# Order of the weight loads and projection uses in the second half of the z phase (row blocks 2 and 3: v/forget, k, q and the SGU pair)

A Trainium2 kernel in Tile, reviewed for correctness before it was run.

## The reference

~~~python
import math
import jax, jax.numpy as jnp
from jax import lax
import numpy as np
D_MODEL = 1024
BATCH = 1
SEQ = 2048
DEPTH = 1
N_MIXERS = 4
MIXER_WIDTH = D_MODEL // 4
D_MIX = N_MIXERS * MIXER_WIDTH
SGU_HEADS = 4
SGU_CHUNK = 128
S5_GROUP = 16
S5_GROUPS = MIXER_WIDTH // S5_GROUP
S5_STATE = 64
S5_DT_MIN = 1e-3
S5_DT_MAX = 1e-1
LRU_HEADS = 4
LRU_CONV = 4
LRU_C = 8.0
FOX_HEADS = 4
FOX_HEAD_DIM = MIXER_WIDTH // FOX_HEADS
ATTN_BLOCK = 128
D_FF = 4 * D_MODEL
RMS_EPS = 1e-6
D_IN_PROJ = 8 * MIXER_WIDTH + FOX_HEADS
kernel_name = "hybrid_parallel_heads_sgu_s5_rglru_fox"
def rms_norm(x, g):
    xf = x.astype(jnp.float32)
    y = xf * lax.rsqrt(jnp.mean(jnp.square(xf), axis=-1, keepdims=True) + RMS_EPS)
    return (y * g.astype(jnp.float32)).astype(x.dtype)
def group_rms_norm(y, g):
    bsz, seq, _ = y.shape
    yf = y.astype(jnp.float32).reshape(bsz, seq, N_MIXERS, MIXER_WIDTH)
    yf = yf * lax.rsqrt(jnp.mean(jnp.square(yf), axis=-1, keepdims=True) + RMS_EPS)
    return (yf.reshape(bsz, seq, D_MIX) * g.astype(jnp.float32)).astype(y.dtype)
def _linear_combine(e1, e2):
    a1, b1 = e1
    a2, b2 = e2
    return a1 * a2, a2 * b1 + b2
def _complex_linear_combine(e1, e2):
    a1r, a1i, b1r, b1i = e1
    a2r, a2i, b2r, b2i = e2
    ar = a2r * a1r - a2i * a1i
    ai = a2r * a1i + a2i * a1r
    br = a2r * b1r - a2i * b1i + b2r
    bi = a2r * b1i + a2i * b1r + b2i
    return ar, ai, br, bi
def sgu_mixer(u, v, norm_g, w_s, b_s):
    bsz, seq, _ = u.shape
    u = jax.nn.gelu(u)
    v = rms_norm(jax.nn.gelu(v), norm_g)
    mask = jnp.tril(jnp.ones((SGU_CHUNK, SGU_CHUNK), w_s.dtype))
    vh = v.reshape(bsz, seq // SGU_CHUNK, SGU_CHUNK, SGU_HEADS, MIXER_WIDTH // SGU_HEADS)
    mixed = jnp.einsum('hts,bcshd->bcthd', w_s * mask, vh) + b_s.T[None, None, :, :, None]
    return u * mixed.reshape(bsz, seq, MIXER_WIDTH)
def s5_mixer(u, lam_re, lam_im, log_dt, b_re, b_im, c_re, c_im, d, glu_w, glu_b):
    bsz, seq, _ = u.shape
    f32 = jnp.float32
    uf = u.astype(f32)
    lam_re = lam_re.astype(f32)
    lam_im = lam_im.astype(f32)
    dt = jnp.exp(log_dt.astype(f32))[:, None]
    mag = jnp.exp(lam_re * dt)
    abar_re = mag * jnp.cos(lam_im * dt)
    abar_im = mag * jnp.sin(lam_im * dt)
    denom = jnp.square(lam_re) + jnp.square(lam_im)
    num_re = abar_re - 1.0
    num_im = abar_im
    fac_re = (num_re * lam_re + num_im * lam_im) / denom
    fac_im = (num_im * lam_re - num_re * lam_im) / denom
    b_re = b_re.astype(f32)
    b_im = b_im.astype(f32)
    bbar_re = fac_re[..., None] * b_re - fac_im[..., None] * b_im
    bbar_im = fac_re[..., None] * b_im + fac_im[..., None] * b_re
    ug = uf.reshape(bsz, seq, S5_GROUPS, S5_GROUP)
    bu_re = jnp.einsum('blgh,gph->blgp', ug, bbar_re)
    bu_im = jnp.einsum('blgh,gph->blgp', ug, bbar_im)
    a_re = jnp.broadcast_to(abar_re, bu_re.shape)
    a_im = jnp.broadcast_to(abar_im, bu_im.shape)
    _, _, s_re, s_im = lax.associative_scan(
        _complex_linear_combine, (a_re, a_im, bu_re, bu_im), axis=1)
    y = (jnp.einsum('blgp,ghp->blgh', s_re, c_re.astype(f32))
         - jnp.einsum('blgp,ghp->blgh', s_im, c_im.astype(f32)))
    y = y.reshape(bsz, seq, MIXER_WIDTH) + d.astype(f32) * uf
    y = jax.nn.gelu(y)
    y = y * jax.nn.sigmoid(y @ glu_w.astype(f32) + glu_b.astype(f32))
    return y.astype(u.dtype)
def causal_depthwise_conv(x, w, b):
    out = lax.conv_general_dilated(
        x, w[:, None, :], window_strides=(1,), padding=[(LRU_CONV - 1, 0)],
        dimension_numbers=('NWC', 'WIO', 'NWC'), feature_group_count=x.shape[-1])
    return out + b
def rglru_mixer(x, gate, conv_w, conv_b, wa, ba, wx, bx, lam):
    bsz, seq, _ = x.shape
    f32 = jnp.float32
    xc = causal_depthwise_conv(x, conv_w, conv_b)
    xh = xc.reshape(bsz, seq, LRU_HEADS, MIXER_WIDTH // LRU_HEADS)
    r = jax.nn.sigmoid(jnp.einsum('blhi,hij->blhj', xh, wa) + ba).reshape(bsz, seq, MIXER_WIDTH)
    i = jax.nn.sigmoid(jnp.einsum('blhi,hij->blhj', xh, wx) + bx).reshape(bsz, seq, MIXER_WIDTH)
    log_a = -LRU_C * r.astype(f32) * jax.nn.softplus(-lam.astype(f32))
    a = jnp.exp(log_a)
    b = jnp.sqrt(-jnp.expm1(2.0 * log_a)) * (i * xc).astype(f32)
    _, h = lax.associative_scan(_linear_combine, (a, b), axis=1)
    return h.astype(x.dtype) * jax.nn.gelu(gate)
def forgetting_attention(q, k, v, log_f):
    bsz, seq, n_heads, hd = q.shape
    c = jnp.cumsum(log_f, axis=1).transpose(0, 2, 1)
    scale = hd ** -0.5
    neg = jnp.finfo(jnp.float32).min
    out_blocks = []
    for blk in range(seq // ATTN_BLOCK):
        q0, q1 = blk * ATTN_BLOCK, (blk + 1) * ATTN_BLOCK
        s = jnp.einsum('bqhd,bkhd->bhqk', q[:, q0:q1], k[:, :q1],
                       preferred_element_type=jnp.float32) * scale
        s = s + c[:, :, q0:q1, None] - c[:, :, None, :q1]
        q_pos = jnp.arange(q0, q1)[:, None]
        k_pos = jnp.arange(q1)[None, :]
        s = jnp.where(k_pos <= q_pos, s, neg)
        p = jax.nn.softmax(s, axis=-1).astype(v.dtype)
        out_blocks.append(jnp.einsum('bhqk,bkhd->bqhd', p, v[:, :q1]))
    return jnp.concatenate(out_blocks, axis=1)
def fox_mixer(q, k, v, f_logit, b_f):
    bsz, seq, _ = q.shape
    shp = (bsz, seq, FOX_HEADS, FOX_HEAD_DIM)
    log_f = jax.nn.log_sigmoid((f_logit + b_f).astype(jnp.float32))
    o = forgetting_attention(q.reshape(shp), k.reshape(shp), v.reshape(shp), log_f)
    return o.reshape(bsz, seq, MIXER_WIDTH)
def setup_inputs(seed: int = 0) -> dict:
    key = jax.random.key(seed)
    ks = iter(jax.random.split(key, 40))
    f32 = jnp.float32
    def nrm(shape, scale):
        return jax.random.normal(next(ks), shape, f32) * scale
    def gain(shape):
        return 1.0 + 0.02 * jax.random.normal(next(ks), shape, f32)
    L = DEPTH
    W = MIXER_WIDTH
    hd_lru = W // LRU_HEADS
    x = jax.random.normal(next(ks), (BATCH, SEQ, D_MODEL), f32)
    norm1_g = gain((L, D_MODEL))
    w_in = nrm((L, D_MODEL, D_IN_PROJ), D_MODEL ** -0.5)
    sgu_norm_g = gain((L, W))
    sgu_w = nrm((L, SGU_HEADS, SGU_CHUNK, SGU_CHUNK), SGU_CHUNK ** -0.5)
    sgu_b = 1.0 + 0.1 * jax.random.normal(next(ks), (L, SGU_HEADS, SGU_CHUNK), f32)
    s5_lambda_re = -0.5 + 0.01 * jax.random.normal(next(ks), (L, S5_GROUPS, S5_STATE), f32)
    s5_lambda_im = (jnp.pi * jnp.arange(S5_STATE, dtype=f32))[None, None, :] \
        + 0.01 * jax.random.normal(next(ks), (L, S5_GROUPS, S5_STATE), f32)
    s5_log_dt = jax.random.uniform(next(ks), (L, S5_GROUPS), f32,
                                   minval=math.log(S5_DT_MIN), maxval=math.log(S5_DT_MAX))
    s5_b_re = nrm((L, S5_GROUPS, S5_STATE, S5_GROUP), (2.0 * S5_GROUP) ** -0.5)
    s5_b_im = nrm((L, S5_GROUPS, S5_STATE, S5_GROUP), (2.0 * S5_GROUP) ** -0.5)
    s5_c_re = nrm((L, S5_GROUPS, S5_GROUP, S5_STATE), (2.0 * S5_STATE) ** -0.5)
    s5_c_im = nrm((L, S5_GROUPS, S5_GROUP, S5_STATE), (2.0 * S5_STATE) ** -0.5)
    s5_d = nrm((L, W), 0.5)
    s5_glu_w = nrm((L, W, W), W ** -0.5)
    s5_glu_b = nrm((L, W), 0.01)
    lru_conv_w = nrm((L, LRU_CONV, W), LRU_CONV ** -0.5)
    lru_conv_b = nrm((L, W), 0.01)
    lru_wa = nrm((L, LRU_HEADS, hd_lru, hd_lru), hd_lru ** -0.5)
    lru_ba = nrm((L, LRU_HEADS, hd_lru), 0.01)
    lru_wx = nrm((L, LRU_HEADS, hd_lru, hd_lru), hd_lru ** -0.5)
    lru_bx = nrm((L, LRU_HEADS, hd_lru), 0.01)
    a_pow = jax.random.uniform(next(ks), (L, W), f32, minval=0.9, maxval=0.999)
    sig = a_pow ** (1.0 / LRU_C)
    lru_lambda = jnp.log(sig) - jnp.log1p(-sig)
    fox_fgate_b = 2.0 + 0.1 * jax.random.normal(next(ks), (L, FOX_HEADS), f32)
    mix_norm_g = gain((L, D_MIX))
    w_out = nrm((L, D_MIX, D_MODEL), D_MIX ** -0.5)
    norm2_g = gain((L, D_MODEL))
    w_mlp_in = nrm((L, D_MODEL, D_FF), D_MODEL ** -0.5)
    w_mlp_out = nrm((L, D_FF, D_MODEL), D_FF ** -0.5)
    final_g = gain((D_MODEL,))
    return {
        "x": x, "norm1_g": norm1_g, "w_in": w_in,
        "sgu_norm_g": sgu_norm_g, "sgu_w": sgu_w, "sgu_b": sgu_b,
        "s5_lambda_re": s5_lambda_re, "s5_lambda_im": s5_lambda_im, "s5_log_dt": s5_log_dt,
        "s5_b_re": s5_b_re, "s5_b_im": s5_b_im, "s5_c_re": s5_c_re, "s5_c_im": s5_c_im,
        "s5_d": s5_d, "s5_glu_w": s5_glu_w, "s5_glu_b": s5_glu_b,
        "lru_conv_w": lru_conv_w, "lru_conv_b": lru_conv_b, "lru_wa": lru_wa, "lru_ba": lru_ba,
        "lru_wx": lru_wx, "lru_bx": lru_bx, "lru_lambda": lru_lambda,
        "fox_fgate_b": fox_fgate_b,
        "mix_norm_g": mix_norm_g, "w_out": w_out, "norm2_g": norm2_g,
        "w_mlp_in": w_mlp_in, "w_mlp_out": w_mlp_out, "final_g": final_g,
    }
def reference(x, norm1_g, w_in, sgu_norm_g, sgu_w, sgu_b,
              s5_lambda_re, s5_lambda_im, s5_log_dt, s5_b_re, s5_b_im, s5_c_re, s5_c_im,
              s5_d, s5_glu_w, s5_glu_b,
              lru_conv_w, lru_conv_b, lru_wa, lru_ba, lru_wx, lru_bx, lru_lambda,
              fox_fgate_b, mix_norm_g, w_out, norm2_g, w_mlp_in, w_mlp_out, final_g):
    split_points = [MIXER_WIDTH * i for i in range(1, 9)]
    for l in range(DEPTH):
        h = rms_norm(x, norm1_g[l])
        z = h @ w_in[l]
        a_u, a_v, b_in, c_x, c_gate, d_q, d_k, d_v, d_f = jnp.split(z, split_points, axis=-1)
        y_a = sgu_mixer(a_u, a_v, sgu_norm_g[l], sgu_w[l], sgu_b[l])
        y_b = s5_mixer(b_in, s5_lambda_re[l], s5_lambda_im[l], s5_log_dt[l],
                       s5_b_re[l], s5_b_im[l], s5_c_re[l], s5_c_im[l],
                       s5_d[l], s5_glu_w[l], s5_glu_b[l])
        y_c = rglru_mixer(c_x, c_gate, lru_conv_w[l], lru_conv_b[l],
                          lru_wa[l], lru_ba[l], lru_wx[l], lru_bx[l], lru_lambda[l])
        y_d = fox_mixer(d_q, d_k, d_v, d_f, fox_fgate_b[l])
        y = jnp.concatenate([y_a, y_b, y_c, y_d], axis=-1)
        y = group_rms_norm(y, mix_norm_g[l])
        x = x + y @ w_out[l]
        h = rms_norm(x, norm2_g[l])
        x = x + jnp.square(jax.nn.relu(h @ w_mlp_in[l])) @ w_mlp_out[l]
    return rms_norm(x, final_g)
_first_inputs = setup_inputs
def setup_inputs(seed=0):
    import zlib
    import numpy as np
    out = dict(_first_inputs(seed))
    spreads = {}
    factors = {}
    for name, (base, spread) in spreads.items():
        noise = np.random.default_rng([zlib.crc32(name.encode()), seed]).standard_normal(out[name].shape)
        drawn = base * np.exp(spread * noise) if base else spread * noise
        out[name] = __import__('jax').numpy.asarray(drawn.astype(out[name].dtype))
    for name, factor in factors.items():
        out[name] = (out[name] * factor).astype(out[name].dtype)
    return out
_narrow_inputs = setup_inputs
def setup_inputs(seed=0):
    out = dict(_narrow_inputs(seed))
    wider = {'norm1_g': 3.0,
     'sgu_norm_g': 12.0,
     's5_lambda_re': 12.0,
     's5_glu_b': 12.0,
     'lru_ba': 12.0,
     'lru_bx': 12.0,
     'fox_fgate_b': 6.32,
     'mix_norm_g': 4.24,
     'norm2_g': 4.17,
     'final_g': 3.3}
    for name, times in wider.items():
        mean = out[name].mean()
        out[name] = (mean + times * (out[name] - mean)).astype(out[name].dtype)
    return out
_drawn_inputs = setup_inputs
def setup_inputs(seed=0):
    import zlib
    import numpy as np
    out = dict(_drawn_inputs(seed))
    spreads = {}
    factors = {'s5_lambda_re': 200.0,
     's5_glu_b': 2.756,
     'lru_ba': 5.301,
     'lru_bx': 3.875,
     's5_lambda_im': 31.008,
     's5_log_dt': 31.872,
     's5_b_re': 41.576,
     's5_b_im': 42.24,
     's5_c_re': 41.752,
     's5_c_im': 42.712}
    for name, (base, spread) in spreads.items():
        noise = np.random.default_rng([zlib.crc32(name.encode()), seed]).standard_normal(out[name].shape)
        drawn = base * np.exp(spread * noise) if base else spread * noise
        out[name] = __import__('jax').numpy.asarray(drawn.astype(out[name].dtype))
    for name, factor in factors.items():
        out[name] = (out[name] * factor).astype(out[name].dtype)
    return out
~~~

## The kernel before

This version passed the check below.

Parts that the change does not touch are left out, as marked.

~~~python
from contextlib import ExitStack
import concourse.bass as bass
import concourse.tile as tile
from concourse import mybir
F32 = mybir.dt.float32
F32R = mybir.dt.float32r
BF16 = mybir.dt.bfloat16
I32 = mybir.dt.int32
AF = mybir.ActivationFunctionType
ALU = mybir.AluOpType
AX = mybir.AxisListType
PSUM = bass.MemoryType.PSUM
DRAM = bass.MemoryType.DRAM
ADD, SUB, MUL, MAX = ALU.add, ALU.subtract, ALU.mult, ALU.max
EPS = 1e-6
SP, ACT, DVE, POOL = (getattr(mybir.EngineType, n) for n in ("SP", "Activation", "DVE", "Pool"))
def rsqrt_(nc, pool, out, ss, inv_n, nm, eng=None):
    shp = list(ss.shape)
    m = pool.tile(shp, F32, tag=nm + "m", name=nm + "m")
    y = pool.tile(shp, F32, tag=nm + "y", name=nm + "y")
    t = pool.tile(shp, F32, tag=nm + "t", name=nm + "t")
    v = nc.vector
# ... lines 23 to 47 left out
def transpose_split(nc, ps, ident, h_tiles, g_col, hiT, loT, ncol=8):
    for k in range(ncol):
        pt = ps.tile([128, 512], F32, tag="tp", name="tp")
# ... lines 51 to 56 left out
class Small:
    def __init__(self, nc, pool, shape, nm):
        self.nc, self.pool, self.shape, self.nm, self.n = nc, pool, list(shape), nm, 0
    def t(self, dt=F32):
        self.n += 1
        nm = f"{self.nm}{self.n}"
        return self.pool.tile(self.shape, dt, tag=nm, name=nm)
# ... lines 64 to 78 left out
    def exp(self, x):
        MAGIC = 12582912.0
# ... lines 81 to 106 left out
    def cos_sin(self, th):
        MAGIC = 12582912.0
# ... lines 109 to 113 left out
        PI = 3.1415925
# ... lines 115 to 140 left out
def row_bcast(nc, pool, src, n, nm):
    t = pool.tile([128, n], F32, tag=nm, name=nm)
    nc.sync.dma_start(out=t, in_=src.partition_broadcast(128))
    return t
def col(nc, pool, src, n, nm):
    t = pool.tile([128, n], F32, tag=nm, name=nm)
# ... lines 147 to 187 left out
class Banks:
    def use(self, pool, tag):
        self.pool, self.tag = pool, tag
    def tile(self, shape, dt, tag, name):
        return self.pool.tile(shape, dt, tag=self.tag, name=name)
RSETUP, RSTAGE = 0.25, 1.3
NRAW = 3
G0 = (1, 1, 1, 1)
R0, R1 = 1.2, 1.3
LF = 6.5
IDLE = ("c0", "c1", "xc0", "xc1", "sq")
QA, QS = (SP,), ()
AFTER = (mybir.EngineType.DVE,)
LC1, LC2, LA2, LA3 = 6.0, 21.0, 6.0, 9.0
def z_phase(tc, cst, A, S, T, ck, right, s5ps, setup, rows, stage, forget):
    nc = tc.nc
    D = 1024
    NQ = T // 512
    NH = NQ // 2
    MMT = 1 / 2.4e3
    ident = cst["ident"]
    with ExitStack() as es:
        mine = ExitStack()
        P = lambda n, b, **k: es.enter_context(tc.tile_pool(name=n, bufs=b, reuse_waits="tile", **k))
        R = lambda n, b, **k: mine.enter_context(tc.tile_pool(name=n, bufs=b, reuse_waits="tile", side="right", **k))
# ... lines 213 to 222 left out
        xp = early.enter_context(tc.tile_pool(name="z_x", bufs=4, reuse_waits="tile", side="right"))
        ps_z = P("z_psz", 4, space=PSUM)
        ps_m = P("z_psm", 4, space=PSUM)
        s5ps.use(ps_m, "m")
        g1 = col(nc, one, A["norm1_g"][0], 8, "g1")
        K = {}
        def consts_c():
            cw = one.tile([128, 4, 2], F32, tag="cw", name="cw")
# ... lines 231 to 239 left out
            s2 = one.tile([128, 2], F32, tag="s2", name="s2")
            sp = Small(nc, one, [128, 2], "lsp").softplus_neg(lam)
            nc.vector.tensor_scalar(out=s2, in0=sp, scalar1=-2.0, scalar2=None, op0=MUL)
            wg = one.tile([128, 2, 2, 128], F32, tag="wg", name="wg")
# ... lines 244 to 249 left out
        def consts_a():
            K["sg_g"] = row_bcast(nc, one, A["sgu_norm_g"][0], 256, "sgg")
            wsr = mp.tile([128, 4, 128], F32, tag="c1", name="wsr")
            nc.sync.dma_start(out=wsr, in_=A["sgu_w"][0].rearrange("h t s -> t h s"))
            bsT = one.tile([128, 4], F32, tag="bsT", name="bsT")
# ... lines 255 to 257 left out
        def consts_a2(wsr):
            wsT = one.tile([128, 4, 128], F32, tag="wsT", name="wsT")
            wps = ps_m.tile([128, 4, 128], F32, tag="m", name="wps")
# ... lines 261 to 267 left out
        W = 256
        COLS = dict(cx=[(3 * W, 256)], gb=[(4 * W, 256), (2 * W, 256)], vf=[(7 * W, 260)], k=[(6 * W, 256)],
                    q=[(5 * W, 256)], uv=[(0, 512)])
        def quiet(fn, engines):
            with ExitStack() as e:
                for eng in engines:
                    e.enter_context(behind(tc, eng))
                return fn()
        def load(nm, shared=False, after=None):
            return quiet(lambda: load_(nm, shared), AFTER if after is None else after)
        def load_(nm, shared):
# ... lines 279 to 281 left out
            for i, k0 in enumerate(range(0, 8, kper)):
                wh = wp.tile([128, kper, n], F32R, tag="wh", name="wh")
                wl = wp.tile([128, kper, n], F32R, tag="wl", name="wl")
                if shared and i < len(IDLE):
                    raw = mp.tile([128, 512], F32, tag=IDLE[i], name="raw0")[:, 0:n].rearrange("p (k f) -> p k f", k=1)
                elif rp:
                    raw = rp[0].tile([128, kper, n], F32, tag="raw", name="raw")
                else:
                    if i % 2 == 0:
                        two = st.tile([128, 2, 512], F32, tag="gg", name="raws")
# ... lines 292 to 309 left out
        def prep(qi, groups=(4,)):
            hl = hp.tile([128, 2, 8, 512], F32R, tag="hl", name="hl")
            hTs[qi] = hl[:, 0], hl[:, 1]
            hi, lo = hTs[qi]
            ss = sm.tile([128, 4], F32, tag="ss", name="ss")
            rs = sm.tile([128, 4], F32, tag="rs", name="rs")
            for n, batch in enumerate(groups):
                j0 = sum(groups[:n])
                xs = {}
                for j in range(j0, j0 + batch):
                    xt = xp.tile([128, D], F32, tag="x", name="x")
                    nc.sync.dma_start(out=xt, in_=A["x"][0, qi * 512 + j * 128:qi * 512 + (j + 1) * 128, :])
                    jk = mp.tile([128, D], BF16, tag="jk", name="jk")
# ... lines 323 to 331 left out
                for j in range(j0, j0 + batch):
                    sl = slice(j * 128, (j + 1) * 128)
                    for k0 in (0, 4):
                        pt = ps_m.tile([128, 4, 128], F32, tag="m", name="tp")
# ... lines 336 to 342 left out
        def mm_tok(hT, j, ws):
            n = ws[0][0].shape[-1]
            pz = ps_z.tile([128, n], F32, tag="z", name="z")
# ... lines 346 to 354 left out
        def mm_ch(hT, b, ws):
            pz = ps_z.tile([128, 512], F32, tag="z", name="z")
# ... lines 357 to 365 left out
        def conv(qi, b, pz):
            cx = mp.tile([128, 3 + 512], F32, tag="cx", name="cx")
# ... lines 368 to 372 left out
            tail = sm.tile([128, 3], F32, tag=f"ct{b}", name=f"ct{b}")
            nc.gpsimd.tensor_copy(out=tail, in_=cx[:, 512:515])
            state["cx", b] = tail
            xc = mp.tile([128, 512], F32, tag=f"xc{b}", name=f"xc{b}")
# ... lines 377 to 382 left out
        def mix_c1(qi, b, xc):
            gs = []
            for gi, bias in ((0, K["ba"]), (1, K["bx"])):
                pg = ps_m.tile([128, 512], F32, tag="m", name="pg")
                nc.tensor.matmul(pg, lhsT=K["wg"][:, gi, b, :], rhs=xc, start=True, stop=True)
                g = mp.tile([128, 512], F32, tag=f"c{gi}", name=f"c{gi}")
# ... lines 389 to 394 left out
            rc = mp.tile([128, 3 + 512], F32, tag="cx", name="rc")[:, 0:512]
            nc.gpsimd.tensor_scalar(out=rc, in0=r, scalar1=-1.0, scalar2=1.0, op0=MUL, op1=ADD)
            nc.vector.reciprocal(out=rc, in_=rc)
            sq = mp.tile([128, 512], F32, tag="sq", name="sq")
# ... lines 399 to 403 left out
            h = mp.tile([128, 512], F32, tag=f"xc{b}", name=f"h{b}")
            init = 0.0 if qi == 0 else state["h", b]
            nc.vector.tensor_tensor_scan(out=h, data0=a, data1=sq, initial=init, op0=MUL, op1=ADD)
            ht = sm.tile([128, 1], F32, tag=f"ht{b}", name=f"ht{b}")
# ... lines 408 to 410 left out
        def scale_rows(qi, c0, y, nm):
            ss = sm.tile([128, 4], F32, tag=nm + "ss", name=nm + "ss")
            rs = sm.tile([128, 4], F32, tag=nm + "rs", name=nm + "rs")
            for j in range(4):
                jk = mpa.tile([128, 256], BF16, tag="jka", name="jka")
# ... lines 416 to 421 left out
        def mix_c2(qi, gg, j):
            hs = state["hs", qi]
            ph = ps_m.tile([128, 256], F32, tag="m", name="ph")
# ... lines 425 to 429 left out
        def mix_a2(qi, uvs, h):
            y = uvs[:, :, 0:256]
            pm = ps_m.tile([128, 4, 64], F32, tag="m", name="pm")
            nc.tensor.matmul(pm, lhsT=K["wsT"][:, h, :], rhs=uvs[:, :, 256 + h * 64:320 + h * 64], start=True, stop=True)
            nc.vector.scalar_tensor_tensor(out=y[:, :, h * 64:(h + 1) * 64], in0=pm, scalar=K["bsT"][:, h:h + 1],
                                           in1=uvs[:, :, h * 64:(h + 1) * 64], op0=ADD, op1=MUL)
            if h == 3:
                scale_rows(qi, 0, y, "ny")
        def use(qi, nm, ws):
            hT = hTs[qi]
            tsl = slice(qi * 512, (qi + 1) * 512)
            if nm == "cx":
                for b in range(2):
                    xc = conv(qi, b, mm_ch(hT, b, ws))
                    ck.after(LC1, mix_c1, qi, b, xc)
                gg = state["gg", qi]
                for j in range(4):
                    ck.after(LC2 + 1.3 * j, mix_c2, qi, gg, j)
            elif nm in ("q", "k"):
                qk = 0 if nm == "q" else 1
                sc = 0.125 if nm == "q" else 1.0
                for b in range(2):
                    pz = mm_ch(hT, b, ws)
                    hi = st.tile([128, 512], F32R, tag="qh", name="qh")
                    lo = st.tile([128, 512], F32R, tag="ql", name="ql")
                    nc.scalar.activation(out=hi, in_=pz, func=AF.Copy, scale=sc)
                    nc.vector.scalar_tensor_tensor(out=lo, in0=pz, scalar=sc, in1=hi.bitcast(F32), op0=MUL, op1=SUB)
                    for s, t, e in ((0, hi, nc.scalar), (1, lo, nc.gpsimd)):
                        e.dma_start(out=S["qk"][qk, 2 * b:2 * b + 2, s, :, tsl], in_=t.bitcast(F32))
            elif nm == "gb":
                gg = st.tile([128, 2, 512], F32, tag="gg", name="gg").rearrange("p j (k f) -> p (j k) f", f=256)
                state["gg", qi] = gg
                for j in range(4):
                    pz = mm_tok(hT, j, ws)
                    nc.scalar.activation(out=gg[:, j, :], in_=pz[:, 0:256], func=AF.Gelu_apprx_tanh)
                    zb = st.tile([128, 256], F32, tag="zb", name="zb")
                    nc.scalar.copy(out=zb, in_=pz[:, 256:512])
                    r0 = qi * 512 + j * 128
                    nc.scalar.dma_start(out=S["zb"][r0:r0 + 128, :], in_=zb)
            elif nm == "uv":
                uvs = mpa.tile([128, 4, 512], F32, tag="uvs", name="uvs")
                ss = sm.tile([128, 4], F32, tag="ass", name="ass")
                rs = sm.tile([128, 4], F32, tag="ars", name="ars")
                for j in range(4):
                    pz = mm_tok(hT, j, ws)
                    nc.scalar.activation(out=uvs[:, j, :], in_=pz, func=AF.Gelu_apprx_tanh)
                    jk = mpa.tile([128, 256], BF16, tag="jka", name="jka")
                    nc.scalar.activation(out=jk, in_=uvs[:, j, 256:], func=AF.Square, accum_out=ss[:, j:j + 1])
                rsqrt_(nc, sm, rs, ss, 1.0 / 256, "na")
                for j in range(4):
                    nc.vector.scalar_tensor_tensor(out=uvs[:, j, 256:], in0=uvs[:, j, 256:], scalar=rs[:, j:j + 1],
                                                   in1=K["sg_g"], op0=MUL, op1=MUL)
                for h in range(4):
                    ck.after((LA3 if qi == 3 else LA2) + 1.3 * h, mix_a2, qi, uvs, h)
            else:
                for j in range(4):
                    if qi == 0 and j:
                        while state["tiles"] <= j:
                            next(state["ahead"])
                    pz = mm_tok(hT, j, ws)
                    vt = st.tile([128, 4, 2, 64], F32R, tag="qh", name="vt")
                    pv = pz[:, 0:256].rearrange("p (h d) -> p h d", h=4)
                    nc.scalar.copy(out=vt[:, :, 0, :], in_=pv)
                    nc.vector.tensor_tensor(out=vt[:, :, 1, :], in0=pv, in1=vt[:, :, 0, :].bitcast(F32), op=SUB)
                    nc.scalar.copy(out=S["fl"][:, qi * 4 + j, :], in_=pz[:, 256:260])
                    r0 = qi * 512 + j * 128
                    nc.gpsimd.dma_start(out=S["v"][r0:r0 + 128], in_=vt.bitcast(F32))
        def open_stage():
            mine.close()
            rp.clear()
            pools = [right.enter_context(tc.tile_pool(name=n, bufs=b, reuse_waits="tile", side="right"))
                     for n, b in (("b_big", 1), ("b_wk", 2), ("b_w1", 1))]
            ck.set_fill(stage(pools, s5ps, state["zs"], lambda: st.tile([128, 2, 512], F32, tag="gg", name="raws")), RSTAGE)
        ws = {}
        first = prep(0, G0)
        next(first)
        ws["vf"] = load("vf", True, ())
        next(first)
        next(first)
        ck.set_fill(first, R0)
        state["ahead"] = first
        use(0, "vf", ws["vf"])
        ck.drain()
        ws["k"] = load("k")
        second = prep(1)
        ck.set_fill(second, R1)
        use(0, "k", ws["k"])
        ck.drain()
        quiet(consts_a, QA)
        use(1, "vf", ws["vf"])
        ws["uv"] = load("uv")
        tables = setup(sp5, s5ps)
        quiet(lambda: next(tables), QS)
        ck.set_fill(tables, RSETUP)
        use(1, "k", ws["k"])
        ws["q"] = load("q")
        consts_c()
        for qi in (0, 1):
            use(qi, "uv", ws["uv"])
            if qi == 1:
                ws["gb"] = load("gb")
            use(qi, "q", ws["q"])
        ws["cx"] = load("cx")
        for qi in range(4):
            if qi in (1, 2):
                nxt = prep(qi + 1)
                ck.set_fill(nxt, 0.6)
            use(qi, "gb", ws["gb"])
            if qi == 3:
                early.close()
                state["zs"] = rows(right.enter_context(tc.tile_pool(name="b_z", bufs=1, reuse_waits="tile")))
                ws["vf"] = load("vf")
            use(qi, "cx", ws["cx"])
            if qi in (1, 2):
                ck.drain()
            ck.set_fill(tables, RSETUP)
        ck.drain()
        ck.after(LC2 + 5.0, open_stage)
        ws["k"] = load("k")
        use(2, "vf", ws["vf"])
        use(3, "vf", ws["vf"])
        ws["uv"] = load("uv")
        ck.after(LF, forget)
        use(2, "k", ws["k"])
        use(2, "uv", ws["uv"])
        use(3, "k", ws["k"])
        ws["q"] = load("q")
        use(3, "uv", ws["uv"])
        use(2, "q", ws["q"])
        use(3, "q", ws["q"])
        ck.flush()
J = 8
NPR = 8
def s5_scratch(dp):
    return dict(G=dp.tile([NPR, 128, 2, 128], F32, name="s5G"), CA=dp.tile([NPR, 128, 2, 2, 128], F32, name="s5CA"),
                W=dp.tile([NPR, 2, 128, 128], F32, name="s5W"), TB=dp.tile([NPR, 128, 2, 256], F32, name="s5TB"))
def s5_setup(tc, cst, A, D5, r8_all, pool, ps):
    nc = tc.nc
    ident = cst["ident"]
    v, gp = nc.vector, nc.gpsimd
    NP = 4
    T = lambda shape, nm, dt=F32: pool.tile(shape, dt, tag=nm, name=nm)
    zero = T([128, 2, 128], "gs")[:, 0, :]
    gp.memset(zero, 0.0)
    z3 = zero.rearrange("p (o b) -> p o b", o=1)
    gp.dma_start(out=D5["W"].rearrange("r w p f -> p (r w) f"), in_=z3.to_broadcast([128, 2 * NPR, 128]))
    for two in range(2):
        sl = slice(two * 64, (two + 1) * 64)
        for ri in range(2):
            gp.dma_start(out=D5["CA"][:, sl, ri, 1 - two].rearrange("r p f -> p r f"),
                         in_=z3[sl].to_broadcast([64, NPR, 128]))
    for half in range(NPR // NP):
        p0 = half * NP
        prs = slice(p0, p0 + NP)
        pre = T([128, NP], "lre")
        pim = T([128, NP], "lim")
        ldt = T([128, NP], "ldt")
        bre, bim = T([128, NP, 16], "bre"), T([128, NP, 16], "bim")
        craw = [T([64, 2, 64], f"craw{ri}") for ri in range(2)]
        dT = T([16, 2 * NP], "dT")
        for t, n in ((pre, "s5_lambda_re"), (pim, "s5_lambda_im")):
            nc.sync.dma_start(out=t, in_=A[n][0].rearrange("(r two) p -> (two p) r", two=2)[:, prs],
                              allow_slow_non_contiguous=True)
        ld = A["s5_log_dt"][0].rearrange("(r two) -> two r", two=2)
        for two in range(2):
            nc.sync.dma_start(out=ldt[two * 64:(two + 1) * 64, :], in_=ld[two, prs].partition_broadcast(64))
        for t, n in ((bre, "s5_b_re"), (bim, "s5_b_im")):
            nc.sync.dma_start(out=t, in_=A[n][0].rearrange("(r two) p h -> (two p) r h", two=2)[:, prs, :])
        for raw, n in zip(craw, ("s5_c_re", "s5_c_im")):
            for r in range(NP):
                src = A[n][0].rearrange("(r two) h p -> r h two p", two=2)[p0 + r]
                nc.sync.dma_start(out=raw[r * 16:(r + 1) * 16], in_=src)
        nc.sync.dma_start(out=dT, in_=A["s5_d"][0].rearrange("(g h) -> h g", h=16)[:, 2 * p0:2 * p0 + 2 * NP],
                          allow_slow_non_contiguous=True)
        yield
        m = Small(nc, pool, [128, NP], "s5s")
        dt = m.exp(ldt)
        mag = m.exp(m.tt(pre, dt, MUL))
        e1 = m.cos_sin(m.tt(pim, dt, MUL))
        a1 = m.tt(mag, e1[0], MUL), m.tt(mag, e1[1], MUL)
        nr = m.ts(a1[0], -1.0, ADD)
        den = m.tt(pre, pre, MUL)
        den = m.tt(den, m.tt(pim, pim, MUL), ADD)
        v.reciprocal(out=den, in_=den)
        fr = m.tt(m.tt(m.tt(nr, pre, MUL), m.tt(a1[1], pim, MUL), ADD), den, MUL)
        fi = m.tt(m.tt(m.tt(a1[1], pre, MUL), m.tt(nr, pim, MUL), SUB), den, MUL)
        a2 = m.cmul(a1, a1)
        a4 = m.cmul(a2, a2)
        r2 = m.tt(mag, mag, MUL)
        r4 = m.tt(r2, r2, MUL)
        m.tt(r4, r4, MUL, out=r8_all[:, prs])
        yield
        ABr, ABi = T([128, NP, J, 16], "ABr"), T([128, NP, J, 16], "ABi")
        t1, t2 = T([128, NP, 64], "st1"), T([128, NP, 64], "st2")
        def cmul_b(or_, oi, xr, xi, s, sh):
            n = 1
            for x in sh:
                n *= x
            sr = s[0].rearrange("p (r o) -> p r o", o=1)
            si = s[1].rearrange("p (r o) -> p r o", o=1)
            if len(sh) == 2:
                sr = s[0].rearrange("p (r o q) -> p r o q", o=1, q=1)
                si = s[1].rearrange("p (r o q) -> p r o q", o=1, q=1)
            sr, si = sr.to_broadcast([128, NP] + list(sh)), si.to_broadcast([128, NP] + list(sh))
            x1, x2 = t1[:, :, :n], t2[:, :, :n]
            if len(sh) == 2:
                x1 = x1.rearrange("p r (a b) -> p r a b", a=sh[0])
                x2 = x2.rearrange("p r (a b) -> p r a b", a=sh[0])
            v.tensor_tensor(out=x1, in0=xr, in1=sr, op=MUL)
            v.tensor_tensor(out=x2, in0=xi, in1=si, op=MUL)
            v.tensor_tensor(out=or_, in0=x1, in1=x2, op=SUB)
            v.tensor_tensor(out=x1, in0=xr, in1=si, op=MUL)
            v.tensor_tensor(out=x2, in0=xi, in1=sr, op=MUL)
            v.tensor_tensor(out=oi, in0=x1, in1=x2, op=ADD)
        cmul_b(ABr[:, :, 7, :], ABi[:, :, 7, :], bre, bim, (fr, fi), [16])
        cmul_b(ABr[:, :, 6, :], ABi[:, :, 6, :], ABr[:, :, 7, :], ABi[:, :, 7, :], a1, [16])
        cmul_b(ABr[:, :, 4:6, :], ABi[:, :, 4:6, :], ABr[:, :, 6:8, :], ABi[:, :, 6:8, :], a2, [2, 16])
        cmul_b(ABr[:, :, 0:4, :], ABi[:, :, 0:4, :], ABr[:, :, 4:8, :], ABi[:, :, 4:8, :], a4, [4, 16])
        yield
        CAr, CAi = T([128, NP, J + 1, 16], "CAr"), T([128, NP, J + 1, 16], "CAi")
        for t, raw in ((CAr, craw[0]), (CAi, craw[1])):
            pc = ps.tile([128, 64], F32, tag="m", name="pc")
            transpose(nc, out=pc, in_=raw.rearrange("q two p -> q (two p)"), ident=ident[:64, :64])
            v.tensor_copy(out=t[:, :, 0, :], in_=pc.rearrange("p (r h) -> p r h", h=16))
        yield
        cmul_b(CAr[:, :, 1, :], CAi[:, :, 1, :], CAr[:, :, 0, :], CAi[:, :, 0, :], a1, [16])
        cmul_b(CAr[:, :, 2:4, :], CAi[:, :, 2:4, :], CAr[:, :, 0:2, :], CAi[:, :, 0:2, :], a2, [2, 16])
        cmul_b(CAr[:, :, 4:8, :], CAi[:, :, 4:8, :], CAr[:, :, 0:4, :], CAi[:, :, 0:4, :], a4, [4, 16])
        cmul_b(CAr[:, :, 8, :], CAi[:, :, 8, :], CAr[:, :, 4, :], CAi[:, :, 4, :], a4, [16])
        v.tensor_scalar(out=CAi, in0=CAi, scalar1=-1.0, scalar2=None, op0=MUL)
        for ri, t in enumerate((CAr, CAi)):
            for two in range(2):
                sl = slice(two * 64, (two + 1) * 64)
                gp.dma_start(out=D5["CA"][prs, sl, ri, two].rearrange("r p f -> p r f"),
                             in_=t[sl, :, 1:, :].rearrange("p r m h -> p r (m h)"))
        yield
        ka = T([16, NP, 2, 128], "ka")
        for r in range(NP):
            gs = T([128, 2, 128], "gs")
            for ri, t in enumerate((ABr, ABi)):
                pg = ps.tile([128, 128], F32, tag="m", name="pgt")
                transpose(nc, out=pg, in_=t[:, r].rearrange("p j h -> p (j h)"), ident=ident)
                v.tensor_copy(out=gs[:, ri, :], in_=pg)
            gp.dma_start(out=D5["G"][p0 + r], in_=gs)
            yield
            for two in range(2):
                sl = slice(two * 64, (two + 1) * 64)
                pk = ps.tile([16, 128], F32, tag="m", name="pk")
                for ri, (b, c) in enumerate(((ABr, CAr), (ABi, CAi))):
                    nc.tensor.matmul(pk, lhsT=b[sl, r, 7, :], rhs=c[sl, r, 0:8, :].rearrange("p m h -> p (m h)"),
                                     start=(ri == 0), stop=(ri == 1))
# ... lines 681 to 701 left out
        for a in range(8):
# ... lines 703 to 706 left out
            if a < 7:
                if a == 0:
                    nxt, E = ob, e
                else:
                    E = m.unit(m.cmul(E, e))
# ... lines 712 to 714 left out
def s5_rows(tc, pool, zb, T):
    zs = []
    for cb in range(T // J // 128):
        z = pool.tile([128, J, 256], F32, tag=f"zs{cb}", name=f"zs{cb}")
# ... lines 719 to 721 left out
def s5_stage(tc, cst, A, D5, r8_all, zs, ys, pools, ps, T=2048):
# ... lines 723 to 726 left out
    NC = T // J
    CB = NC // 128
    glw = big.tile([128, 2, 256], F32, tag="glw", name="glw")
    nc.sync.dma_start(out=glw, in_=A["s5_glu_w"][0].rearrange("(k p) f -> p k f", p=128))
    glb = big.tile([128, 256], F32, tag="glb", name="glb")
    nc.sync.dma_start(out=glb, in_=A["s5_glu_b"][0].partition_broadcast(128))
    yb = zs
    def part_0(pr):
        Gt = wk.tile([128, 2, 128], F32, tag="G", name="G")
        nc.sync.dma_start(out=Gt, in_=D5["G"][pr])
        Wt = wk.tile([128, 2, 128], F32, tag="W", name="W")
        for two in range(2):
            nc.sync.dma_start(out=Wt[:, two], in_=D5["W"][pr, two])
        Ct = wk.tile([128, 2, 2, 128], F32, tag="C", name="C")
        nc.sync.dma_start(out=Ct, in_=D5["CA"][pr])
        Tt = wk.tile([128, 2, 256], F32, tag="T", name="T")
        nc.sync.dma_start(out=Tt, in_=D5["TB"][pr])
        zgs = []
        for cb in range(CB):
            zg = wk.tile([128, 2, J, 16], F32, tag="zg", name="zg")
# ... lines 747 to 749 left out
    def part_u(zgs):
        us = []
        for two in range(2):
            pu = ps.tile([128, NC], F32, tag="m", name="pu")
# ... lines 754 to 756 left out
            u = wk.tile([128, NC], F32, tag=f"u{two}", name=f"u{two}")
# ... lines 758 to 760 left out
    def part_a(pr, Gt, Wt, Ct, Tt, us):
        cos, sin = Tt[:, 0, :NC], Tt[:, 1, :NC]
        pS = ps.tile([128, 2, NC], F32, tag="m", name="pS")
# ... lines 764 to 767 left out
        t = [w1.tile([128, NC], F32, tag=f"r{i}", name=f"r{i}") for i in range(4)]
# ... lines 769 to 775 left out
        q = [w1.tile([128, NC], F32, tag=f"q{i}", name=f"q{i}") for i in range(2)]
        for i in range(2):
            v.tensor_tensor_scan(out=q[i], data0=r8, data1=t[2 * i], initial=0.0, op0=MUL, op1=ADD)
        Sr = w1.tile([128, NC + 1], F32, tag="Sr", name="Sr", bufs=2)
        Si = w1.tile([128, NC + 1], F32, tag="Si", name="Si", bufs=2)
# ... lines 781 to 789 left out
    def part_b(pr, us, Sr, Si, Wt, Ct):
        for cb in range(CB):
            py = ps.tile([128, 2, J, 16], F32, tag="m", name="py")
# ... lines 793 to 827 left out
    ss = big.tile([128, CB * J], F32, tag="bss", name="bss")
    rs = big.tile([128, CB * J], F32, tag="brs", name="brs")
    def glu_a(cb, j):
        pt = ps.tile([128, 2, 128], F32, tag="m", name="pt")
        for b in range(2):
            transpose(nc, out=pt[:, b, :], in_=yb[cb][:, j, b * 128:(b + 1) * 128], ident=ident)
        yT = wk.tile([128, 2, 128], F32, tag="W", name="yT")
        nc.scalar.copy(out=yT, in_=pt)
        return yT
    def glu_b(j, yT, gt):
        pg = ps.tile([128, 256], F32, tag="m", name="pgl")
# ... lines 839 to 841 left out
    JG = 4
    yTs = glu_a(0, 0)
    for n in range(CB * J // JG):
        cb, j0 = n * JG // J, n * JG % J
        gt = big.tile([128, JG, 256], F32, tag="gt", name="gt", bufs=2)
# ... lines 847 to 865 left out
NEG = -1.0e30
PB = 20
ORDER = (2, 3, 1, 0)
class Att:
    def __init__(self, tc, cst, S, es, ck, T=2048, H=4):
# ... lines 871 to 873 left out
        P = lambda n, b, **k: es.enter_context(tc.tile_pool(name=n, bufs=b, reuse_waits="tile", **k))
# ... lines 875 to 884 left out
    def load(self, G, h, eng=None):
# ... lines 886 to 888 left out
        for s in range(2):
            q = self.hd.tile([128, 512], F32R, tag=f"q{s}", name=f"q{s}", bufs=2)
# ... lines 891 to 893 left out
        for c in range(0, G + 1, 2):
            w = min(2, G + 1 - c) * 512
            sl = slice(c * 512, c * 512 + w)
            k = self.hd.tile([128, 1024], F32R, tag="ks", name="ks")
            eng.dma_start(out=k[:, :w].bitcast(F32), in_=S["qk"][1, h, :, :, sl].rearrange("s p t -> (s p) t"))
            n = self.hd.tile([128, 1024], F32, tag="ngc", name="ngc")
# ... lines 900 to 904 left out
    def load_v(self, G, h):
        vs = []
        for c in range(0, G + 1, 2):
            m = min(2, G + 1 - c)
            v = self.vp.tile([128, 8, 2, 64], F32R, tag="vs", name="vs")
# ... lines 910 to 913 left out
    def scores(self, units, us):
        nc, ck = self.nc, self.ck
        with self.tc.high_priority():
            nxt = self.load(*units[0])
        for n, (G, h) in enumerate(units):
            qt, ks, ngc = nxt
            u = us[n]
            ls = self.sm.tile([128, 4, 4], F32, tag="ls", name="ls", bufs=8)
            u["ls"], u["P"] = ls, {}
            for j in range(4):
                mx = self.sm.tile([128, 6], F32, tag="mx", name="mx")
                nm = 0
                cq = self.cm.tile([128, 128], F32, tag="ck", name="ck")
                nc.gpsimd.affine_select(out=cq, in_=ngc[G][:, j * 128:(j + 1) * 128], pattern=[[-1, 128]],
                                        compare_op=ALU.is_ge, fill=NEG, base=0, channel_multiplier=1)
                for c in range(G + 1):
                    w = 512 if c < G else (j + 1) * 128
                    p = self.pp.tile([128, 512], F32, tag="p", name="p")
                    u["P"][j, c] = p
                    s_ = self.ps_s.tile([128, 512], F32, tag="s", name="s")
# ... lines 934 to 943 left out
                    if c == G:
                        ng = self.sm.tile([128, 1], F32, tag="ng", name="ng")
# ... lines 946 to 953 left out
                    if j == 0 and c == 0 and n + 1 < len(units):
                        nxt = self.load(*units[n + 1])
                    self.made += 1
                    yield
    def turn(self, u, G, kk):
        nc = self.nc
        j0 = max(0, kk - 4 * G)
        t = self.ps_t.tile([128, 512], F32, tag="t", name="t")
# ... lines 962 to 966 left out
        hi = self.pt.tile([128, 512], F32R, tag="ph", name="ph")
        lo = self.pt.tile([128, 512], F32R, tag="pl", name="pl")
# ... lines 969 to 971 left out
    def value(self, n, u, G, h, kk, parts, yo):
# ... lines 973 to 975 left out
        if kk == 0:
            u["o"] = self.ps_o.tile([128, 512], F32, tag="o", name="o")
# ... lines 978 to 982 left out
        if kk == nk - 1:
            ob = self.op.tile([128, 512], F32, tag="ob", name="ob", bufs=2)
            nc.scalar.copy(out=ob, in_=o)
            rl = self.sm.tile([128, 4, 1], F32, tag="rl", name="rl", bufs=3)
            lt = self.sm.tile([128, 4, 1], F32, tag="lt", name="lt", bufs=3)
# ... lines 988 to 990 left out
    def unite(self, G, h, ob, rl, yo):
        nc = self.nc
        y = self.ps_t.tile([128, 4, 64], F32, tag="t", name="yt")
# ... lines 994 to 998 left out
    def store(self, G, yo):
        nc, sm = self.nc, self.sm
        ss = sm.tile([128, 4], F32, tag="ss", name="ss", bufs=2)
        rs = sm.tile([128, 4], F32, tag="rs", name="rs", bufs=2)
        for j in range(4):
            jk = self.op.tile([128, self.H * 64], BF16, tag="jk", name="jk")
# ... lines 1005 to 1014 left out
    def run(self, rates):
        self.rates = rates
        H, LAG = self.H, 2
# ... lines 1018 to 1024 left out
        for n, (G, h) in enumerate(units):
# ... lines 1026 to 1033 left out
            if h == 0:
                yo = self.op.tile([128, 4, H, 64], F32, tag="yo", name="yo", bufs=2)
# ... lines 1036 to 1047 left out
def forget_gates(tc, cst, A, S, pool, ps, ck, done, T=2048):
    nc = tc.nc
    NT = T // 128
    bf = pool.tile([128, 4], F32, tag="bf", name="bf")
# ... lines 1052 to 1056 left out
    tot = pool.tile([128, 4, NT + 1], F32, tag="tot", name="tot")
    off = pool.tile([128, 4, NT + 1], F32, tag="off", name="off")
    c = pool.tile([128, 4, NT], F32, tag="cc", name="cc")
    cT = pool.tile([4 * NT, 128], F32, tag="cT", name="cT")
    def sums():
        pt = ps.tile([128, NT, 4], F32, tag="m", name="ptot")
# ... lines 1063 to 1067 left out
        pc = ps.tile([128, NT, 4], F32, tag="m", name="pcum")
        nc.tensor.matmul(pc.rearrange("p t h -> p (t h)"), lhsT=cst["upper"], rhs=nff, start=True, stop=True)
        nc.vector.tensor_tensor(out=c, in0=pc.rearrange("p t h -> p h t"), in1=off[:, :, 0:NT], op=ADD)
    def rows():
        pT = ps.tile([4 * NT, 128], F32, tag="m", name="pcT")
# ... lines 1073 to 1079 left out
def wout_weights(tc, cst, A, ks, wp, raws, ws):
# ... lines 1081 to 1087 left out
    for k in ks:
# ... lines 1089 to 1092 left out
        wh = wp.tile([128, 1024], F32R, tag=f"h{k}", name=f"h{k}")
        wl = wp.tile([128, 1024], F32R, tag=f"l{k}", name=f"l{k}")
# ... lines 1095 to 1103 left out
def wout_jobs(tc, cst, ws, S, x, tiles, pools, ps_t, ps_o, ready, late):
# ... lines 1105 to 1124 left out
    def fetch(n):
        tt, ks, _ = jobs[n]
        y = yp.tile([128, 1024], F32, tag="y", name="y")
        nc.sync.dma_start(out=y[:, :len(ks) * 128], in_=S["ys"][tt * 128:(tt + 1) * 128, ks[0] * 128:(ks[-1] + 1) * 128])
        ys[n] = y
    def turn(n, i):
        m = min(4, len(jobs[n][1]) - i)
        hi = tp.tile([128, 4, 128], F32R, tag="hi", name="hi")
        lo = tp.tile([128, 4, 128], F32R, tag="lo", name="lo")
        pt = ps_t[0].tile([128, 4, 128], F32, tag="t", name="tp")
# ... lines 1135 to 1155 left out
    while n < len(jobs):
        tt, ks, src = jobs[n]
        xp.append(xp.pop(0))
        xt = xp[-1].tile([128, 1024], F32, tag="x", name="x")
# ... lines 1160 to 1183 left out
RAW = 2
class MLP:
    def __init__(self, tc, cst, final_g, x1, w1, w2, out, T=2048):
# ... lines 1187 to 1193 left out
        self.P = lambda n, b, **k: self.es.enter_context(tc.tile_pool(name=n, bufs=b, reuse_waits="tile", **k))
        P = self.P
# ... lines 1196 to 1206 left out
    def load1(self, half, i):
        nc, KD = self.nc, self.KD
        wh = self.w1p.tile([128, KD, 128], F32R, tag="w1h", name="w1h")
        wl = self.w1p.tile([128, KD, 128], F32R, tag="w1l", name="w1l")
        raw = self.w1p.tile([128, KD, 128], F32, tag="raw", name="raw", bufs=RAW)
# ... lines 1212 to 1214 left out
    def prep(self, half):
        nc, D = self.nc, self.D
        for q in range(self.NQ):
            ss = self.sm.tile([128, 4], F32, tag="ss", name="ss")
            rs = self.sm.tile([128, 4], F32, tag="rs", name="rs")
            xs = []
            for j in range(4):
                r0 = half * self.HT + q * 512 + j * 128
                xt = self.hp.tile([128, D], F32, tag="h", name="h")
                nc.sync.dma_start(out=xt, in_=self.x1[r0 // 128])
                jk = self.jkp.tile([128, D], BF16, tag="jk", name="jk")
# ... lines 1226 to 1233 left out
            hi = self.big.tile([128, self.KD, 512], F32R, tag="hi", name="hi")
            lo = self.big.tile([128, self.KD, 512], F32R, tag="lo", name="lo")
            self.hT[half, q] = (hi, lo)
            yield from transpose_split(nc, self.ps_t, self.cst["ident"], xs, self.cst["g2"], hi, lo, self.KD)
    def run(self):
# ... lines 1239 to 1248 left out
        NS = self.FF // 256
        gf = gp.tile([128, D], F32, tag="gf", name="gf")
        nc.sync.dma_start(out=gf, in_=self.final_g.partition_broadcast(128))
        acc = {}
        def mlp_in(half, s):
            ws, hid = [], []
            for sub in range(2):
# ... lines 1256 to 1258 left out
                hh = hidp.tile([128, HT], F32R, tag="hh", name="hh")
                hl = hidp.tile([128, HT], F32R, tag="hl", name="hl")
# ... lines 1261 to 1264 left out
            for sub, q in order:
                pt = ps_i.tile([128, 512], F32, tag="pi", name="pi")
# ... lines 1267 to 1271 left out
                r = tmp.tile([128, 512], F32, tag="r", name="r")
# ... lines 1273 to 1278 left out
        def mlp_out(half, s, hid):
            last = s == NS - 1
            ws = []
            for sub in range(2):
                f0 = s * 256 + sub * 128
                wh = w2p.tile([128, D], F32R, tag="w2h", name="w2h")
                wl = w2p.tile([128, D], F32R, tag="w2l", name="w2l")
                raw = w2p.tile([128, D], F32, tag="raw", name="raw", bufs=RAW)
# ... lines 1287 to 1289 left out
            for tt in range(NTT):
                tsl = slice(tt * 128, (tt + 1) * 128)
                r0 = half * HT + tt * 128
                if s == 0:
                    acc[tt] = accp.tile([128, D], F32, tag="acc", name="acc")
                    nc.sync.dma_start(out=acc[tt], in_=self.x1[r0 // 128])
                for n in range(D // 512):
                    nsl = slice(n * 512, (n + 1) * 512)
                    po = ps_o.tile([128, 512], F32, tag="po", name="po")
# ... lines 1299 to 1304 left out
                if last:
                    ss = sm.tile([128, 1], F32, tag="fss", name="fss")
                    rs = sm.tile([128, 1], F32, tag="frs", name="frs")
                    jk = jkp.tile([128, D], BF16, tag="jk", name="jk")
# ... lines 1309 to 1325 left out
RATES = 2.3, 0.5
NX, NO, XB = 2, 3, 2
def hybrid_kernel(tc, A, out, T=2048):
    nc = tc.nc
    with ExitStack() as top:
        cp = top.enter_context(tc.tile_pool(name="const", bufs=1))
        dp = top.enter_context(tc.tile_pool(name="scratch", bufs=1, space=DRAM))
        ident = cp.tile([128, 128], F32, name="ident")
# ... lines 1334 to 1337 left out
        S = dict(fl=cp.tile([128, T // 128, 4], F32, name="fl"),
                 zb=dp.tile([T, 256], F32, name="zb"), qk=dp.tile([2, 4, 2, 64, T], F32, name="qk"),
                 v=dp.tile([T, 4, 2, 64], F32, name="v"), ys=dp.tile([T, 1024], F32, name="ys"),
                 negc=dp.tile([4, T], F32, name="negc"), x1=[dp.tile([128, 1024], F32, name=f"x1_{t}") for t in range(T // 128)])
        D5 = s5_scratch(dp)
        r8 = cp.tile([128, NPR], F32, name="r8")
        pool = lambda es, n, b, **k: es.enter_context(tc.tile_pool(name=n, bufs=b, reuse_waits="tile", **k))
        def consts(a1):
            ones = a1.tile([128, 128], F32, name="ones")
            nc.gpsimd.memset(ones, 1.0)
            upper = a1.tile([128, 128], F32, name="upper")
# ... lines 1349 to 1351 left out
            ii = cp.tile([128, 64], F32, name="ii")
# ... lines 1353 to 1355 left out
        with tc.manual_schedule(engines={mybir.EngineType.PE}):
# ... lines 1357 to 1367 left out
            def bank():
# ... lines 1369 to 1373 left out
                return p.tile([128, 512], F32, tag=t, name="po")
            def beside(p, ps, zs, gg):
# ... lines 1376 to 1382 left out
                yield from wout_weights(tc, cst, A, range(6), w6, [lambda: wo[0].tile([128, 1024], F32, tag="y", name="raw"),
# ... lines 1384 to 1390 left out
                late = [wout_weights(tc, cst, A, (k,), wp, [lambda: wo[2][0].tile([128, 1024], F32, tag="x", name="raw")], ws) for k in (6, 7)]
# ... lines 1392 to 1396 left out
            st["at"] = at = Att(tc, cst, S, ea, ck, T)
            p5.use(at.ps_t, "t")
            ps_t[0] = at.ps_t
            at.run(RATES)
            ew.close()
            ea.close()
            M = MLP(tc, cst, A["final_g"], S["x1"], A["w_mlp_in"][0], A["w_mlp_out"][0], out, T)
# ... lines 1404 to 1419 left out
_INS = ["x", "norm1_g", "w_in", "sgu_norm_g", "sgu_w", "sgu_b",
# ... lines 1421 to 1423 left out
def kernel(**inputs):
# ... lines 1425 to 1429 left out
    for name in _INS:
        a = _np.ascontiguousarray(inputs[name])
        arrays[f"in_{name}_dram"] = a
        aps[name] = nc.dram_tensor(f"in_{name}_dram", a.shape, mybir.dt.from_np(a.dtype), kind="ExternalInput").ap()
    out = nc.dram_tensor("out_0_dram", (1, 2048, 1024), F32, kind="ExternalOutput").ap()
# ... lines 1435 to 1439 left out
~~~

## The change

The tail of `z_phase` projects row blocks 2 and 3 through the vf, k, q and uv weights. The new order loads q directly after the vf uses and runs k and q for both blocks. It loads uv between the k and the q uses and finishes with the two SGU projections. This puts the attention operands in `S["qk"]` earlier and leaves the SGU work, which attention does not need, at the end before `ck.flush()`.

~~~diff
--- before.py
+++ after.py
@@ -547,17 +547,17 @@
         ck.after(LC2 + 5.0, open_stage)
         ws["k"] = load("k")
         use(2, "vf", ws["vf"])
         use(3, "vf", ws["vf"])
-        ws["uv"] = load("uv")
+        ws["q"] = load("q")
         ck.after(LF, forget)
         use(2, "k", ws["k"])
-        use(2, "uv", ws["uv"])
         use(3, "k", ws["k"])
-        ws["q"] = load("q")
-        use(3, "uv", ws["uv"])
+        ws["uv"] = load("uv")
         use(2, "q", ws["q"])
         use(3, "q", ws["q"])
+        use(2, "uv", ws["uv"])
+        use(3, "uv", ws["uv"])
         ck.flush()
 J = 8
 NPR = 8
 def s5_scratch(dp):
~~~

## The check

The check is the build for the chip, then a run in the instruction-level simulator with its race detector on. The run must end, and the outputs must be finite and agree with the reference within bounds. The ways it can end:

A. it passes
B. a data race: two accesses to the same memory (SBUF, PSUM or DRAM) that nothing orders, a PSUM bank conflict among them
C. a semaphore race: a wait that different increments can meet, or an increment or clear that is not ordered with a wait and can change what the wait sees
D. deadlock or hang: instructions wait on each other for ever, whether the build finds the cycle, the simulator stops, or the run times out
E. NaN or inf turns up in an output or on the way
F. wrong values: finite, but they differ from the reference by more than the check allows
G. a read of memory that was never written or still holds another tile's data, or an access out of bounds
H. the build refuses the kernel: no space, an operand or instruction that the hardware rules do not allow, or a check of the builder such as low-precision accumulation
I. the chip stops the program with an error

## The review, before the run

The arithmetic is untouched. What changes is the PE program order (the PE is under `manual_schedule`), the order of first writes within each tag, and where the deferred `ck.after` jobs land.

**Weight slots (`wh`/`wl`).** The sizes suggest 8 chunks for vf, uv and gb, and 4 for k, q and cx. The old tail alternates 8+4. In the new tail, q takes 4 of the slots vf frees. uv takes the other 4 plus the 4 from k, after `use(3, "k")` is written. q and uv together need 12, no more than before. Safe.

**Raw staging.** `load("uv")` now falls after `open_stage` (26 µs), so `rp` is empty and it uses the `gg` path that `load("q")` used before. A uv chunk of 512 columns fits half of `[128, 2, 512]`. The conversions need no later PE work. Probably safe; the slicing line is not shown.

**q/k tiles and DRAM.** `qh`, `ql` and the writes to `S["qk"]` and `S["ys"]` go through tracked tiles. Reordering adds no unordered access.

**PSUM.** `ps_z` has 4 slots, and each `pz` is drained by ACT (and DVE for q/k and vf). `pm` rotates through `ps_m`, whose writers follow PE order. No bank is shared without an order.

**`hTs`.** Blocks 2 and 3 stay live to the end, as before.

**`uvs` and `jka` in `mpa`: least trust.** `use(2, "uv")` ends by deferring `mix_a2` to LA2 + 1.3h = 6.0, 7.3, 8.6 and 9.9 µs. These jobs read and rewrite `uvs(2)`. The last one calls `scale_rows`, which writes `jka` tiles.

One accurate fp32r product looks like three terms times eight k-steps, 24 matmuls. By `MMT = 1 / 2.4e3`, 512 columns cost 24 × 512 / 2400 = 5.12 µs. A q or k use is two of these, 10.24 µs. Every pair of uv uses in the old code had such a use between: `use(0, "q")` between blocks 0 and 1, `use(3, "k")` between blocks 2 and 3. So 9.9 < 10.24, and all four `mix_a2` jobs were written before the next `uvs`.

LC2 shows the same fit: 21 + 3.9 = 24.9 against 25.6 µs until the next `xc0`. Only block 3, with no successor, gets the longer `LA3 = 9.0`. Delays fitted this closely point to one buffer for `uvs` (8 KiB per partition), although the pool line is not shown.

Now `use(3, "uv")` directly follows `use(2, "uv")`. The code order becomes:
1. `mm_tok(3, j=0)`, 5.12 µs, with no job due.
2. Gelu into `uvs(3)`, then Square into a `jka` tile.
3. `mm_tok(3, j=1)`, during which `mix_a2(2, 0..3)` and `scale_rows(2)` with its `jka` tiles are written.

With one `uvs` slot, the first Gelu of block 3 waits for the release of `uvs(2)`. That release needs `scale_rows(2)`, whose Square reads `uvs(2)` into a `jka` tile. Tiles of tag `jka` are first written in code order, so this Square follows the Square of block 3, j=0. That Square reads what the blocked Gelu must write. The cycle closes: `uvs(3)` → `uvs(2)` release → `scale_rows` `jka` → block 3 `jka` → `uvs(3)`. More `jka` slots would not help; a second `uvs` slot would.

The PE alone does not close the loop, since `pz` has free slots and `mix_a2(2, h)` can issue. The blockage is on slots, and the build finds it.

**Flush.** `mix_a2(3, h)` is emitted by `ck.flush()` before `es` closes. Safe, only less hidden.

**Numerics.** Same operands and same accumulation within each product.

If `mpa` has two buffers for `uvs`, nothing else found here breaks.

Chances: A 0.30, B 0.02, C 0.01, D 0.60, E 0.01, F 0.01, G 0.02, H 0.03, I 0.00
Forecast: D

## The result

The version deadlocked.

~~~text
DeadlockException: Deadlock detected!
Tile uvs_5807 (needed by I-5835, InstActivation from kernel.py::475) is waiting for a slot of tag 'uvs' (without tag= or offset=, a tile's tag is its name) of pool 'z_mixa' (bufs=1); all of that tag's slots are held by uvs_5391.
Tile ks_6100 (needed by I-6101, InstDMACopy from kernel.py::898) is waiting for a slot of tag 'ks' (without tag= or offset=, a tile's tag is its name) of pool 'a_hd' (bufs=3); all of that tag's slots are held by ks_6073, ks_6077, ks_6096.
Tile ngc_6102 (needed by I-6103, InstDMACopy from kernel.py::900) is waiting for a slot of tag 'ngc' (without tag= or offset=, a tile's tag is its name) of pool 'a_hd' (bufs=3); all of that tag's slots are held by ngc_6075, ngc_6079, ngc_6098.
Tile vs_6279 (needed by I-6280, InstDMACopy from kernel.py::910) is waiting for a slot of tag 'vs' (without tag= or offset=, a tile's tag is its name) of pool 'a_v' (bufs=3); all of that tag's slots are held by vs_6104, vs_6106, vs_6277.
Tile q0_6302 (needed by I-6303, InstDMACopy from kernel.py::892) is waiting for a slot of tag 'q0' (without tag= or offset=, a tile's tag is its name) of pool 'a_hd' (bufs=2); all of that tag's slots are held by q0_6069, q0_6092.
Tile q1_6304 (needed by I-6305, InstDMACopy from kernel.py::892) is waiting for a slot of tag 'q1' (without tag= or offset=, a tile's tag is its name) of pool 'a_hd' (bufs=2); all of that tag's slots are held by q1_6071, q1_6094.
If the tiles on a line above must be live at the same time, raise bufs= for their tag or give some of them another tag.
  line 1435, in kernel: with tile.TileContext(nc) as tc:
~~~

## The repair

A later version passed the same check. Against the failing version:

~~~diff
--- before.py
+++ after.py
@@ -545,23 +545,23 @@
             ck.set_fill(tables, RSETUP)
         ck.drain()
         ck.after(LC2 + 5.0, open_stage)
         ws["k"] = load("k")
         use(2, "vf", ws["vf"])
         use(3, "vf", ws["vf"])
         ws["q"] = load("q")
         ck.after(LF, forget)
         use(2, "k", ws["k"])
+        use(2, "q", ws["q"])
         use(3, "k", ws["k"])
         ws["uv"] = load("uv")
-        use(2, "q", ws["q"])
+        use(2, "uv", ws["uv"])
         use(3, "q", ws["q"])
-        use(2, "uv", ws["uv"])
         use(3, "uv", ws["uv"])
         ck.flush()
 J = 8
 NPR = 8
 def s5_scratch(dp):
     return dict(G=dp.tile([NPR, 128, 2, 128], F32, name="s5G"), CA=dp.tile([NPR, 128, 2, 2, 128], F32, name="s5CA"),
                 W=dp.tile([NPR, 2, 128, 128], F32, name="s5W"), TB=dp.tile([NPR, 128, 2, 256], F32, name="s5TB"))
 def s5_setup(tc, cst, A, D5, r8_all, pool, ps):
     nc = tc.nc
~~~

## Why

**What the message names.** Counting back from the diff's line 547, `kernel.py::475` is the Gelu `nc.scalar.activation(out=uvs[:, j, :], in_=pz, func=AF.Gelu_apprx_tanh)`. Pool `z_mixa` (bufs=1) holds one `uvs`.

**Which blocks.** From uvs_5807 to I-5835 there is room for `ss`, `rs`, `pz` and exactly 24 matmuls. This assumes tiles and instructions share one counter, as neighbouring numbers suggest, and that one product is 24 matmuls; the body of `mm_tok` is left out. So no deferred job lies in between, and this is the j=0 Gelu.

- Between the uv uses of blocks 1 and 2 lie four `gb` uses, 16 products or 384 matmuls, plus eight `mm_ch` products from cx (192). The gap of 416 is too small for that.
- If 5391 and 5807 were blocks 0 and 1, the same work would have to fit between 5807 and the attention tile q0_6069.
- So uvs_5391 is block 2 and uvs_5807 is block 3.

**Code order and the cycle.** A product of 512 columns costs 24 × 512 / 2400 = 5.12 µs. After the change:

1. `use(2, "uv", ws["uv"])` writes uvs_5391. It defers `mix_a2` by `LA2 + 1.3 * h`: 6.0, 7.3, 8.6 and 9.9 µs.
2. `use(3, "uv", ws["uv"])` follows at once. Its j=0 product ends at 5.12 µs with no job due.
3. The Gelu into uvs_5807 and the Square into a `jka` tile are written.
4. The jobs of block 2 are written next. The last calls `scale_rows`, which also takes `jka` tiles.

The holder is first in code. The waiter comes next, and the holder's last users come after the waiter. The Gelu of step 3 waits for uvs_5391 to be released. That needs step 4. The first `jka` write of step 4 must follow the `jka` write of step 3, which reads the output of the blocked Gelu.

In the old order a k or q use (10.24 µs) stood between blocks 0 and 1 and between 2 and 3. So 9.9 < 10.24, and step 4 was written before the next `uvs`.

**The other five lines follow from this.** The PE keeps program order. The matmul of `mix_a2` for block 3 reads uvs_5807, so attention matmuls behind it cannot issue. The loads run ahead until their slots are full. For G=2, `load` makes two `ks` chunks: 6073 and 6077 belong to the first load, 6096 to the second, and 6100 finds all three slots taken.

**The repair.** Moving `use(2, "uv", ws["uv"])` ahead of `use(3, "q", ws["q"])` removes the fault. It puts 10.24 µs of PE work between the two uv uses again, so `scale_rows` of block 2 is written before block 3's first `jka`. That cures the order and does not silence the check. By the inferred times the last job is due 0.34 µs before block 3's uv use begins and 5.46 µs before its first Gelu. A large enough `LA2` would bring the fault back (not run); how large depends on the clock's code, which is left out.

Moving `use(2, "q", ws["q"])` ahead of `use(3, "k", ws["k"])` does nothing for `uvs`. The `uvs` argument needs only the first move (not run alone). Two `uvs` slots would also open the cycle, at 8 KiB more per partition (not run; free space not shown).

**Not settled.** The message names no `jka` tile. That link rests on the two shown `tag="jka"` lines and the first-write order of a tag. The clock's code and the end of `scale_rows` are left out.

## On a chip

The build stops here, so no program reaches a chip. The same order, issued anyway, would hang: "Debugging Trainium Hangs" in the Trainium skill gives an unsatisfiable set of dependencies as a usual cause of a kernel hang. That is an inference from that page and the tool message; no chip run is shown.

## The review in hindsight

The review was right in letter and cause. The deciding step was reading the delays against PE time: "So 9.9 < 10.24, and all four `mix_a2` jobs were written before the next `uvs`". From that close fit it inferred a single `uvs` buffer, though the pool line was left out, and the message gives `bufs=1`. It also named the waiting instruction, the first Gelu of block 3, which is line 475. The inferred 24 matmuls per product match the number gap between uvs_5807 and I-5835.

It was also right that "The PE alone does not close the loop", since four `pz` slots cover block 3's four products. It stopped one step short there. It did not follow the PE on to `mix_a2` of block 3, where the stream halts and the attention loads pile up, which explains the other five lines. That does not change the verdict.

The `jka` link stays an inference, because the message lists only tiles that lack a slot.

## What to carry to other kernels

When calls are reordered around deferred jobs, recompute for each single-buffered tile whether its last deferred reader is still written before the first write of the next tile of that tag. Compare the delays with the work that now stands between the two uses. Then look for a second tag that both sides write, since its first-write order can stop the late readers from running ahead. In a deadlock list, find the wait that explains the others: here five of six lines were loads behind a halted PE stream.
